# A change to a kernel

A Trainium2 kernel in raw Bass. Each change is traced through the code before it is run; then its result is given, and at the end why.

## The inputs

From the reference program:

~~~python
D_MODEL = 1024
BATCH = 1
SEQ = 512
DEPTH = 1
DEC_BATCH = 8
DEC_SEQ = 1
PAST_LEN = 4096
PAGE_SIZE = 128
N_META = 16
MIX_WIDTH = D_MODEL
SSM_WIDTH = MIX_WIDTH // 2
CONV_WIDTH = MIX_WIDTH - SSM_WIDTH
SSM_GROUP_CH = 16
SSM_GROUPS = SSM_WIDTH // SSM_GROUP_CH
SSM_STATE = 64
CONV_HEADS = 8
CONV_HEAD_DIM = CONV_WIDTH // CONV_HEADS
CONV_K = 3
N_EXPERTS = 32
TOP_K = 4
D_FF = D_MODEL
SWIGLU_LIMIT = 7.0
SWIGLU_ALPHA = 1.702
MOE_BLOCK = 128
EPS = 1e-5
DT_MIN = 1e-3
DT_MAX = 1e-1
kernel_name = "hymba_s5_shortconv_moe_step"
~~~

The reference program's inputs, by name, type and shape:

~~~text
x_prompt: float32 [1, 512, 1024]
x_sample: float32 [8, 1, 1024]
state_ssm_re: float32 [1, 8, 32, 64]
state_ssm_im: float32 [1, 8, 32, 64]
state_conv: float32 [1, 8, 2, 512]
meta_tokens: float32 [16, 1024]
norm_mix: float32 [1, 1024]
w_in: float32 [1, 1024, 2048]
ssm_a_re: float32 [1, 32, 64]
ssm_a_im: float32 [1, 32, 64]
ssm_log_dt: float32 [1, 32]
ssm_b_re: float32 [1, 32, 64, 16]
ssm_b_im: float32 [1, 32, 64, 16]
ssm_c_re: float32 [1, 32, 16, 64]
ssm_c_im: float32 [1, 32, 16, 64]
ssm_d: float32 [1, 512]
w_glu: float32 [1, 512, 512]
b_glu: float32 [1, 512]
conv_w: float32 [1, 3, 512]
norm_out_ssm: float32 [1, 512]
norm_out_conv: float32 [1, 512]
w_out: float32 [1, 1024, 1024]
norm_ffn: float32 [1, 1024]
w_router: float32 [1, 1024, 32]
b_router: float32 [1, 32]
w_gate_up: float32 [1, 32, 1024, 2048]
b_gate_up: float32 [1, 32, 2048]
w_down: float32 [1, 32, 1024, 1024]
b_down: float32 [1, 32, 1024]
norm_final: float32 [1024]
~~~

## The kernel

This version passes the check below. Parts that the changes do not touch are left out, as marked.

~~~python
import math
from contextlib import ExitStack
import concourse.bass as bass
from concourse import mybir
F32 = mybir.dt.float32
F32R = mybir.dt.float32r
BF16 = mybir.dt.bfloat16
I32 = mybir.dt.int32
U32 = mybir.dt.uint32
ALU = mybir.AluOpType
ACT = mybir.ActivationFunctionType
AX_X = mybir.AxisListType.X
P = 128
D = 1024
KD = D // P
# ... lines 16 to 21 left out
MT = W // P
# ... lines 23 to 33 left out
LIMIT = 7.0
ALPHA = 1.702
GATE_MAX = LIMIT / (1.0 + math.exp(-ALPHA * LIMIT))
# ... lines 37 to 41 left out
FINAL = TOP + 2 * LATE + 2
NPOS = FINAL + 1
# ... lines 44 to 46 left out
UNITS = 24
SWEEP = [(k, half) for k in range(4) for half in range(2)] + [(k, half) for half in range(2) for k in range(4, 8)]
LOADS = 8
# ... lines 50 to 75 left out
        bank = [ctx.enter_context(nc.psum_tensor(f"bank{i}", [P, 512], F32)) for i in range(8)]
        keep = {
            "x": sb(ctx, "x", [P, NT, D]),
            "ident": sb(ctx, "ident", [P, P]),
# ... lines 80 to 87 left out
                "cmix": sb(st, "cmix", [P, MT, TOK]),
# ... lines 89 to 98 left out
def mixer(nc, a, out, scratch, stack, sb, sem, bank, keep, mid):
    def buf(name, shape, dt=F32):
        return sb(stack, name, shape, dt)
    x, ident = keep["x"], keep["ident"]
# ... lines 103 to 248 left out
    def _(act):
# ... lines 250 to 260 left out
        def scale(i):
            n = rows(i)
            act.wait_ge(s["rstd"], 1 + sum(i >= hi for lo, hi in FIRST))
            nc.scalar.activation(xs[i][0:n], x[0:n, i, :], ACT.Copy, scale=ss[0:n, NT + i:NT + i + 1]).then_inc(s["xs"], 1)
# ... lines 265 to 283 left out
        for n, m in enumerate(ORDER):
# ... lines 285 to 288 left out
            if m < MT:
# ... lines 290 to 292 left out
                nc.scalar.activation(u_ch[:, m, 0, DEC0:YC], b1[:, NPROMPT - HALF:REST], ACT.Copy).then_inc(proj_free[n % 2], 1)
            else:
                dst = zg[:, m - 4, 2:2 + TOK]
                nc.scalar.activation(dst[:, 0:HALF], b0[:, 0:HALF], ACT.Copy)
                nc.scalar.activation(dst[:, HALF:TOK], b1[:, 0:REST], ACT.Copy).then_inc(proj_free[n % 2], 1)
        act.wait_ge(s["c_psum"], 1)
        act.wait_ge(s["k_psum"], 1)
        nc.scalar.activation(kT, bank[6][:], ACT.Copy).then_inc(s["k_sb"], 1)
        for j in range(8):
            if j == 2:
                act.wait_ge(s["k_psum"], 2)
                nc.scalar.activation(tkern, bank[6][:], ACT.Copy).then_inc(s["k_sb"], 1)
            act.wait_ge(s["pt_psum"], j + 1)
            r, q = j // 4, j % 4
            nc.scalar.activation(wb[:, r, 4 * q:4 * q + 4, :], bank[PT_BANK[j % 3]][:].rearrange("p (g n) -> p g n", g=4), ACT.Copy).then_inc(s["wb"], 1)
        for j in range(8):
            act.wait_ge(s["v_psum"], j + 1)
            nc.scalar.activation(v_sb[:, :, 2 * j:2 * j + 2, :],
                                 bank[4 + j % 2][:, 0:4 * UC].rearrange("p (g r c) -> p r g c", g=2, r=2), ACT.Copy).then_inc(s["v"], 1)
# ... lines 312 to 315 left out
        def y_out(j):
            g0 = j % 2 + 8 * (j // 2)
            act.wait_ge(s["y_psum"], j + 1)
            nc.scalar.activation(y_blk[:, :, :].rearrange("c t (g h) -> c g t h", h=GCH)[:, g0:g0 + 7:2],
                                 bank[4 + j % 2][0:YC, :].rearrange("c (g t h) -> c g t h", g=4, t=CH), ACT.Copy).then_inc(s["y_blk"], 1)
        def take_channels(m):
            for h in range(2):
                act.wait_ge(s["yt_psum"], 2 * m + h + 1)
                c0 = (2 * m + h) * 4 * YC
                nc.scalar.activation(y_ch[:, c0:c0 + 4 * YC], bank[6 + h][:, 0:4 * YC], ACT.Copy).then_inc(s["y_ch"], 1)
# ... lines 326 to 365 left out
    def _(pool):
        nc.gpsimd.memset(ident[:], 0.0).then_inc(pool_step, 1)
        pool.wait_ge(pool_step, 1)
        nc.gpsimd.affine_select(out=ident[:], in_=ident[:], compare_op=ALU.not_equal, fill=1.0, base=0,
                                pattern=[[-1, P]], channel_multiplier=1).then_inc(s["ident"], 1)
# ... lines 371 to 398 left out
    def _(pe):
        pe.wait_ge(s["ident"], 1)
        pe.wait_ge(norm_in, 16)
        nc.tensor.transpose(bank[0][:, 0:KD], prow[0:KD, :], ident[0:KD, 0:KD]).then_inc(s["prow_psum"], 1)
# ... lines 403 to 405 left out
        def x_transposes(p):
            i, b = FRONT[p], FBANK[p]
            n = rows(i)
            if i == 1:
                pe.wait_ge(s["xs_dve"], 1)
            else:
                pe.wait_ge(s["xs"], p)
            if p >= 3:
                pe.wait_ge(s["hT"], 2 * (p - 2))
            for k in range(KD):
                last = nc.tensor.transpose(bank[b + k // 4][:, (k % 4) * P:(k % 4) * P + n],
                                           xs[i][0:n, k * P:(k + 1) * P], ident[0:n, 0:n])
            last.then_inc(s["xT_psum"], 1)
# ... lines 419 to 421 left out
        nc.tensor.transpose(bank[1][:, 0:PC], prow[:], ident[0:PC, 0:PC]).then_inc(s["prow_psum"], 1)
# ... lines 423 to 616 left out
                nc.tensor.matmul(bank[2 * h + 1][:], mid["cmix"][:, m, 0:P], mid["w_out"][:, MT + m, h * 512:(h + 1) * 512],
                                 start=(m == 0), stop=(m == MT - 1))
        pe.wait_ge(s["glu_sig"], 2 * MT)
        pe.wait_ge(s["ysq"], MT + 1)
        token_sums(7, 300).then_inc(s["sums"], 1)
    @block.vector
    def _(dve):
        count = [0]
        def done(ins):
            count[0] += 1
            ins.then_inc(dve_step, 1)
            dve.wait_ge(dve_step, count[0])
# ... lines 629 to 645 left out
        def take_hT(p):
# ... lines 647 to 649 left out
            for q in range(2):
                tt(hT[:, 4 * q:4 * q + 4, i * P:i * P + n],
                   bank[b + q][:].rearrange("p (k t) -> p k t", k=4)[:, :, 0:n],
                   pcol[:, NM + 4 * q:NM + 4 * q + 4].unsqueeze(2).to_broadcast([P, 4, n]), ALU.mult).then_inc(s["hT"], 1)
# ... lines 654 to 666 left out
        nc.vector.tensor_copy(pcol[:, 0:KD], bank[0][:, 0:KD]).then_inc(s["pcol"], 1)
# ... lines 668 to 674 left out
        nc.vector.tensor_copy(pcol[:, KD:PC], bank[1][:, KD:PC]).then_inc(s["pcol"], 1)
# ... lines 676 to 687 left out
        mag, rho, kk, r, hh, h2, sn, vs, t0, t1, cs, er, ei, er2, ei2, nr, den, cr, ci = (sm[:, i, :] for i in range(19))
# ... lines 689 to 776 left out
        ap_q = [apow[:, c, 1:CH + 1, :].rearrange("p t g -> p g t").unsqueeze(3).to_broadcast(full) for c in range(2)]
        bb = [bbar[:, c].unsqueeze(2).to_broadcast(full) for c in range(2)]
        cc = [ct[:, c].unsqueeze(2).to_broadcast(full) for c in range(2)]
# ... lines 780 to 783 left out
        tt(p_sb[:, 0], p_sb[:, 0], w0, ALU.subtract)
# ... lines 785 to 790 left out
        tt(q_sb[:, 0], q_sb[:, 0], w0, ALU.subtract)
        stt(q_sb[:, 1], q_sb[:, 1], -1.0, w1, ALU.mult, ALU.subtract).then_inc(s["q_ready"], 1)
# ... lines 793 to 797 left out
        while have < NCH:
            n = min(have, NCH - have)
            hi = [rot[:, c, :, have - 1:have].to_broadcast([P, GP, n]) for c in range(2)]
# ... lines 801 to 834 left out
        done(tt(wv[1], wv[1], wv[3], ALU.subtract))
# ... lines 836 to 844 left out
        tt(sr, sr, wv[0], ALU.subtract)
# ... lines 846 to 850 left out
        ab = [apow[:, c, 1, :].unsqueeze(2).to_broadcast([P, GP, NDEC]) for c in range(2)]
# ... lines 852 to 900 left out
def loop_tables(stack, sb):
    return {
# ... lines 903 to 907 left out
        "one_b": sb(stack, "one_b", [P, 1], BF16),
        "bias": sb(stack, "bias", [P, 512], BF16),
        "pos_i": sb(stack, "pos_i", [P, NPOS], I32),
# ... lines 911 to 913 left out
        "zero": sb(stack, "zero", [P, 1]),
        "full": sb(stack, "full", [P, 1]),
        "upper": sb(stack, "upper", [P, 1]),
        "quarter": sb(stack, "quarter", [P, 1]),
        "idx_next": sb(stack, "idx_next", [P, 1], I32),
        "x_hi": sb(stack, "x_hi", [P, KD, P], F32R),
        "x_lo": sb(stack, "x_lo", [P, KD, P], F32R),
# ... lines 921 to 941 left out
def router(nc, a, scratch, stack, sb, sem, bank, keep, mid, tb):
    def buf(name, shape, dt=F32):
        return sb(stack, name, shape, dt)
    x, ident = keep["x"], keep["ident"]
    ymix, cmix, w_out = mid["ymix"], mid["cmix"], mid["w_out"]
    xg, onehot = loop_views(mid)[0], loop_views(mid)[1]
    sq = buf("sq", [P, MT, TOK])
    gffn = buf("gffn", [P, D])
    hf = buf("hf", [P, 2, D])
    xT = buf("xT", [P, 2, KD, P])
    w_r = buf("w_r", [P, KD, E])
# ... lines 953 to 980 left out
    count = buf("count", [E, 1])
    pos_rank_i = buf("pos_rank_i", [P, NPOS], I32)
    pos_rank = buf("pos_rank", [P, NPOS])
# ... lines 984 to 990 left out
    at_pos = buf("at_pos", [E, NPOS], BF16)
# ... lines 992 to 996 left out
    before = buf("before", [E, 1])
# ... lines 998 to 1007 left out
    keep["landed"] = [sem(f"landed{j}") for j in range(LOADS)]
    keep["loop"] = {n: sem("e_" + n) for n in "onehot idx x_in xT_psum x_hi x_lo w_hi w_lo sel_psum bias_used".split()}
# ... lines 1010 to 1024 left out
    unit0 = keep["ring_lo"][:, :, :].rearrange("p (k u) (f n) -> p k u f n", k=KD, f=2)[:, 0, :, 0, :]
# ... lines 1026 to 1033 left out
    def _(sp):
        sp.dma_start(w_r[:], a["w_router"][0].rearrange("(k p) e -> p k e", p=P)).then_inc(s["wr_in"], 16)
        sp.dma_start(b_r[:], a["b_router"].to_broadcast([P, E])).then_inc(s["wr_in"], 16)
        sp.dma_start(gffn[:], a["norm_ffn"].to_broadcast([P, D])).then_inc(s["gffn_in"], 16)
# ... lines 1038 to 1057 left out
        for j in range(6, LOADS):
            weight_load(sp, a, keep, mid, 0, j).then_inc(keep["landed"][j], 16)
    @block.gpsimd
    def _(pool):
# ... lines 1062 to 1076 left out
        g.iota(pos_rank_i[:, FINAL:NPOS], pattern=[[0, 1]], base=E - 1, channel_multiplier=0)
# ... lines 1078 to 1080 left out
        done(g.memset(tb["one_b"][:], 1.0))
# ... lines 1082 to 1084 left out
        for q in range(3):
            done(g.tensor_copy(bparts[:, q], bq[:]))
            if q < 2:
                done(g.tensor_tensor(bq[:], bq[:], bparts[:, q], ALU.subtract))
# ... lines 1089 to 1096 left out
        pool.wait_ge(e["idx"], 1)
# ... lines 1098 to 1100 left out
    def _(act):
        count = [0]
        def near_rsqrt(out, half, v, signal):
            count[0] += 1
            nc.scalar.activation(half, v, ACT.Ln).then_inc(s["act_step"], 1)
            act.wait_ge(s["act_step"], count[0])
            nc.scalar.activation(out, half, ACT.Exp, scale=-0.5).then_inc(signal, 1)
        def take_xT(q):
# ... lines 1109 to 1112 left out
            for c in range(2):
                nc.scalar.activation(xT[:, q % 2, 4 * c:4 * c + 4, 0:n],
                                     bank[4 + c][:].rearrange("p (k t) -> p k t", k=4)[:, :, 0:n], ACT.Copy).then_inc(s["xT"], 1)
        def take_strips(q):
            n = rows(TILES[q])
            act.wait_ge(s["logits"], 2 * q + 1)
            nc.scalar.activation(lT[:, 0:n], bank[6][:, 0:n], ACT.Copy).then_inc(s["xT"], 1)
# ... lines 1120 to 1134 left out
        def spread(q):
            act.wait_ge(s["gates"], q + 1)
            nc.scalar.activation(gate4[:, q], gate[:, TILES[q], :].unsqueeze(1).to_broadcast([P, P // E, E]), ACT.Copy).then_inc(s["gate4"], 1)
        def take_bias(j):
            i, h = TILES[j // 2], j % 2
            act.wait_ge(s["bd_psum"], j + 1)
            nc.scalar.activation(x[0:rows(i), i, h * 512:(h + 1) * 512], bank[BD_BANK[j]][0:rows(i), :], ACT.Copy).then_inc(keep["bd_sb"], 1)
# ... lines 1142 to 1164 left out
        nc.scalar.activation(gT[:, 0:Q * P], bank[0][:], ACT.Copy).then_inc(s["gT"], 1)
# ... lines 1166 to 1171 left out
        nc.scalar.preload_act_table(ACT.Gelu_apprx_sigmoid)
# ... lines 1173 to 1175 left out
        nc.scalar.activation(gT[:, Q * P:NT * P], bank[3][:, 0:P], ACT.Copy).then_inc(s["gT"], 1)
# ... lines 1177 to 1179 left out
        nc.scalar.activation(tb["w_hi0"][:, 0, :].rearrange("p (u n) -> p u n", u=2), unit0, ACT.Copy).then_inc(e["w_hi"], 1)
        for j in range(2 * Q, 2 * NT):
            take_bias(j)
        for h in range(2):
            act.wait_ge(*((s["gT_psum"], 3), (e["xT_psum"], 1))[h])
            nc.scalar.activation(tb["x_hi"][:, 4 * h:4 * h + 4, :].rearrange("p k t -> p (k t)"), bank[XT_BANK[h]][:], ACT.Copy).then_inc(e["x_hi"], 1)
    @block.tensor
    def _(pe):
# ... lines 1188 to 1207 left out
        def x_transposes(q):
            i, n = TILES[q], rows(TILES[q])
            pe.wait_ge(s["x_new"], 2 * q + 2)
            if q >= 1:
                pe.wait_ge(s["xT"], 3 * q - 1)
            for k in range(KD):
                last = nc.tensor.transpose(bank[4 + k // 4][:, (k % 4) * P:(k % 4) * P + n],
                                           x[0:n, i, k * P:(k + 1) * P], ident[0:n, 0:n])
            last.then_inc(s["xT_psum"], 1)
        def strips(q):
# ... lines 1218 to 1222 left out
            for k in range(KD):
# ... lines 1224 to 1251 left out
        for q in range(1, NT):
            if q == 1:
                project(1, 0)
                project(1, 1, {(0, 3): lambda: x_transposes(0)})
            elif q == 2:
                project(2, 0, {(0, 1): lambda: strips(0), (0, 3): lambda: logits(0), (1, 1): lambda: x_transposes(1),
                               (1, 3): lambda: (ranks_before(0), ranks(0))})
                project(2, 1, {(0, 1): lambda: strips(1), (0, 3): lambda: logits(1), (1, 3): lambda: (ranks_before(1), ranks(1))})
            else:
                project(q, 0, {(0, 3): lambda: x_transposes(q - 1), (1, 1): lambda: strips(q - 1), (1, 3): lambda: logits(q - 1)})
                project(q, 1, {(0, 3): lambda: (ranks_before(q - 1), ranks(q - 1))})
        x_transposes(Q)
        pe.wait_ge(s["gate4"], Q)
        for q in range(Q):
            last = nc.tensor.transpose(bank[0][:, q * P:(q + 1) * P], gate4[:, q].rearrange("p c e -> p (c e)"), ident[:])
# ... lines 1267 to 1288 left out
        nc.tensor.transpose(bank[3][:, 0:P], gate4[:, Q].rearrange("p c e -> p (c e)"), ident[:]).then_inc(s["gT_psum"], 1)
        pe.wait_ge(s["extra"], 1)
        nc.tensor.matmul(bank[7][:, 200:200 + NPOS], expert_b[:].to_broadcast([E, P]), at_pos[:], start=True, stop=True)
# ... lines 1292 to 1296 left out
        for c, lhs in enumerate((expert_b[:].to_broadcast([E, P]), ones_b[0:E, :], first_b[:].to_broadcast([E, P]))):
# ... lines 1298 to 1303 left out
        for h in range(2):
            for k in range(4 * h, 4 * h + 4):
                last = nc.tensor.transpose(bank[XT_BANK[h]][:, (k % 4) * P:(k % 4 + 1) * P], xg[:, k * P:(k + 1) * P], ident[:])
# ... lines 1307 to 1309 left out
        for c, b in enumerate((0, 2, 1, 3)):
            last = nc.tensor.matmul(bank[b][:], tb["one_b"][32 * c:32 * c + 3, 0:1].to_broadcast([3, P]),
# ... lines 1312 to 1314 left out
    def _(dve):
# ... lines 1316 to 1331 left out
        dve.wait_ge(keep["sums"], 1)
# ... lines 1333 to 1337 left out
        v.tensor_reduce(fold[:], ident[:].rearrange("p (c e) -> p e c", c=P // E), AX_X, ALU.add)
# ... lines 1339 to 1341 left out
        def tables():
            dve.wait_ge(s["tabs"], 1)
            v.tensor_copy(tb["iota_s"][:], iota_i[:])
            v.tensor_copy(tb["iota_h"][:].rearrange("p (h c) -> p h c", h=2), iota_i[:, 0:S_SLOTS].unsqueeze(1).to_broadcast([P, 2, S_SLOTS]))
# ... lines 1346 to 1351 left out
            v.memset(tb["zero"][:], 0.0)
            v.memset(tb["full"][:], float(P))
            v.tensor_copy(tb["iota_q"][:].rearrange("p (c s) -> p c s", c=4), iota_i[:, 0:Q_SLOTS].unsqueeze(1).to_broadcast([P, 4, Q_SLOTS]))
            v.tensor_scalar(tb["upper"][:], tokv[:, 0:1], S_SLOTS - 0.5, None, ALU.is_gt)
            v.tensor_scalar(tb["quarter"][:], tokv[:, 0:1], Q_SLOTS - 0.5, None, ALU.is_gt)
# ... lines 1357 to 1360 left out
            for c in (2, 3):
                done(v.scalar_tensor_tensor(out=tb["quarter"][:], in0=tokv[:, 0:1], scalar=c * Q_SLOTS - 0.5, in1=tb["quarter"][:], op0=ALU.is_gt, op1=ALU.add))
            v.tensor_tensor(order_col[:], order_col[:], tokv[0:E, 0:1], ALU.subtract)
            v.tensor_tensor(order_row[:], order_row[:], tb["iota_s"][0:E, 0:E], ALU.subtract)
            v.tensor_scalar(tb["spare"][:], tokv[:, 0:1], float(TOK), None, ALU.add)
            done(v.tensor_copy(slotval[:, :, :, 0, 1], tokv[:, 0:1].unsqueeze(2).to_broadcast([P, NT, E])))
# ... lines 1367 to 1391 left out
        def pick_experts(q):
# ... lines 1393 to 1400 left out
            done(v.tensor_tensor(eqk[:], iota_e.unsqueeze(2).to_broadcast([P, E, TOPK]),
                                 topf[:, i, 0:TOPK].unsqueeze(1).to_broadcast([P, E, TOPK]), ALU.is_equal))
# ... lines 1403 to 1407 left out
            v.tensor_tensor(gate[:, i, :], lg[:, i, :], top[:, i, 0:1].to_broadcast([P, E]), ALU.subtract).then_inc(s["sub"], 1)
        def slot_rows(lo, hi):
            return v.scalar_tensor_tensor(out=onehot[:, lo:hi, :], in0=rank[:, lo:hi, 0:1].to_broadcast([P, hi - lo, P]), scalar=tb["zero"][:, 0:1],
                                          in1=tb["iota_s"][:].unsqueeze(1).to_broadcast([P, hi - lo, P]), op0=ALU.subtract, op1=ALU.is_equal)
# ... lines 1412 to 1426 left out
        def gate_parts(q):
            i = TILES[q]
            left = gate
            for c in range(3):
                part = slotval[:, i, :, 1, c]
                done(v.tensor_copy(part, left[:, i, :]))
                if c < 2:
                    done(v.tensor_tensor(rest[:, i, :], left[:, i, :], part, ALU.subtract))
                    left = rest
        def positions():
            dve.wait_ge(s["count_psum"], 1)
            v.scalar_tensor_tensor(out=key_row[:], in0=bank[6][0:E, 300:300 + E], scalar=float(E), in1=order_row[:], op0=ALU.mult, op1=ALU.add)
            v.tensor_copy(count[:], bank[6][0:E, 240:241])
# ... lines 1440 to 1446 left out
            done(v.scalar_tensor_tensor(out=left_over[:], in0=cap[:, 0:1], scalar=-float(Q_SLOTS), in1=count[:], op0=ALU.mult, op1=ALU.add))
# ... lines 1448 to 1450 left out
        def overflow_tables():
# ... lines 1452 to 1455 left out
            v.tensor_copy(tb["pos_i"][:], bank[7][:, 200:200 + NPOS])
            done(v.tensor_copy(before[:], bank[7][0:E, NT * E + 1:NT * E + 2]))
            v.tensor_scalar(begun[:], nth[0:E, 0:NB], before[:, 0:1], None, ALU.is_ge)
            v.tensor_tensor(first_b[:], cap[:, 0:1], before[:], ALU.subtract)
# ... lines 1460 to 1467 left out
            v.tensor_tensor(tb["w_lo0"][:, 0, :].rearrange("p (u n) -> p u n", u=2), unit0,
                            tb["w_hi0"][:, 0, :].rearrange("p (u n) -> p u n", u=2).bitcast(F32), ALU.subtract).then_inc(e["w_lo"], 1)
            for h in range(2):
                dve.wait_ge(e["x_hi"], h + 1)
                c = slice(4 * h, 4 * h + 4)
                last = v.tensor_tensor(tb["x_lo"][:, c, :].rearrange("p k t -> p (k t)"), bank[XT_BANK[h]][:],
                                       tb["x_hi"][:, c, :].rearrange("p k t -> p (k t)").bitcast(F32), ALU.subtract)
# ... lines 1475 to 1479 left out
        v.tensor_tensor(w_r[:], w_r[:], keep["pcol"][:, PC_NF:PC_NF + KD].unsqueeze(2).to_broadcast([P, KD, E]), ALU.mult).then_inc(s["wr"], 1)
# ... lines 1481 to 1510 left out
        v.tensor_scalar(tb["idx_next"][:], sel0[:], MISS, tb["spare"][:, 0:1], ALU.add, ALU.min).then_inc(e["idx"], 1)
        gates(Q)
        overflow_tables()
def experts(nc, a, out, scratch, stack, sb, sem, bank, keep, mid, tb, landed):
    def buf(name, shape, dt=F32):
        return sb(stack, name, shape, dt)
    ident = keep["ident"]
# ... lines 1518 to 1521 left out
    h_hi = buf("h_hi", [P, KD, P], F32R)
    h_lo = buf("h_lo", [P, KD, P], F32R)
    x_s = buf("x_s", [P, MT, P])
    h_s = buf("h_s", [P, MT, P])
# ... lines 1526 to 1529 left out
    g_sb, u_sb, h_sb = (cflat[:, c * 512:(c + 1) * 512] for c in range(3))
    idx_next, zero = tb["idx_next"], tb["zero"]
# ... lines 1532 to 1542 left out
    t0 = {n: v[1] for n, v in keep["spent"].items()}
# ... lines 1544 to 1546 left out
    s = {n: sem("e_" + n) for n in (
        "w_used sel clip sig h hT_psum h_hi h_lo "
        "y_sb y_stored y_out y_free curd turns".split())}
    s.update(keep["loop"])
    block = stack.enter_context(nc.Block())
    gu = ring_lo[:, :, :].rearrange("p (k u) (f n) -> p k u f n", k=KD, f=2)
# ... lines 1553 to 1578 left out
    def _(sp):
# ... lines 1580 to 1587 left out
        def load_behind_wide(e, q, lq, small=False):
            (bias_rows_small if small else bias_rows)(e, q)
            for j in range(LOADS):
                sp.wait_ge(s["w_lo"], UNITS * lq + (4, 8, 14, 16, 18, 20, 22, 24)[j])
                weight_load(sp, a, keep, mid, e, j).then_inc(landed[j], 16)
        def load_behind_small(e, q, sq, small=False):
            (bias_rows_small if small else bias_rows)(e, q)
            for j in range(LOADS):
                sp.wait_ge(t["s_used"], t0["s_used"] + LOADS * sq + (j + 1))
# ... lines 1597 to 1610 left out
        sp.dma_start(gfin, a["norm_final"].unsqueeze(0).to_broadcast([P, D])).then_inc(t["g_in"], 16)
        overflow(sp, lambda b: load_behind_small(over_expert(sp, b), b + NPOS, b + (EARLY + LATE + 1), True))
        sp.wait_ge(t["sums"], t0["sums"] + 1)
# ... lines 1614 to 1616 left out
        for q, i in enumerate(TILES):
# ... lines 1618 to 1620 left out
            elif i < NT - 1:
# ... lines 1622 to 1628 left out
    def _(pool):
        pool.sem_inc(s["y_out"], 1)
        def gather(q, parts=1):
            pool.wait_ge(s["idx"], q + 1)
# ... lines 1633 to 1636 left out
        def scatter(q, side, parts=1):
            pool.wait_ge(s["y_sb"], q + 1)
            pool.sem_inc(s["turns"], 1)
            nc.gpsimd.indirect_dma_start(row_parts["acc", parts], bass.IndirectOffsetOnAxis(ap=row_cur[:, side:side + 1].bitcast(U32), axis=0),
# ... lines 1641 to 1645 left out
        def over(b):
            gather(b + NPOS + 1, 4)
            scatter(b + NPOS, 0, 4)
            added(b + NPOS)
# ... lines 1650 to 1690 left out
        gather(NPOS, 4)
# ... lines 1692 to 1695 left out
        pool.sem_inc(t["sums"], 1)
    @block.scalar
    def _(act):
        def split(loads, lq, j, first=False):
            if j >= 16 and j % 2 == 0:
                act.wait_ge(landed[j // 2 - 4], 16 * loads)
            elif j < 16 and SWEEP[j][1] == 0 and SWEEP[j][0] % 2 == 0:
                act.wait_ge(landed[SWEEP[j][0] // 2], 16 * loads)
            if not first:
                act.wait_ge(s["w_used"], UNITS * lq + (j + 1 - SLOTS))
            nc.scalar.activation(high(j), raw(j), ACT.Copy).then_inc(s["w_hi"], 1)
        def take_x(q):
            act.wait_ge(s["xT_psum"], q + 1)
            for h in range(2):
                nc.scalar.activation(x_hi[:, 4 * h:4 * h + 4, :].rearrange("p k t -> p (k t)"), bank[6 + h][:], ACT.Copy).then_inc(s["x_hi"], 1)
        def take_x_small(q):
            act.wait_ge(s["xT_psum"], q + 1)
            nc.scalar.activation(x_s[:, :, :].rearrange("p j t -> p (j t)"), bank[6][:], ACT.Copy).then_inc(t["x_s"], 1)
        def take_x_quarter(q):
            act.wait_ge(s["xT_psum"], q + 1)
            nc.scalar.activation(x_s[:, 0:2, :].rearrange("p j t -> p (j t)"), bank[6][:, 0:256], ACT.Copy).then_inc(t["x_s"], 1)
        def gated(q, lq, half):
            act.wait_ge(s["w_used"], UNITS * lq + (12, 16)[half])
            if half == 1:
                act.wait_ge(s["h"], 2 * q + 1)
            nc.scalar.activation(g_sb, bank[2 * half][:], ACT.Gelu_apprx_sigmoid).then_inc(s["sig"], 1)
        def take_h(q, half):
            act.wait_ge(s["hT_psum"], 2 * q + half + 1)
            nc.scalar.activation(h_hi[:, 4 * half:4 * half + 4, :].rearrange("p k t -> p (k t)"), bank[6 + half][:], ACT.Copy).then_inc(s["h_hi"], 1)
        def take_y(q, side, banks, widths):
            act.wait_ge(s["y_out"], q + 1)
            act.wait_ge(s["curd"], q + 1)
            for h, (b, n) in enumerate(zip(banks, widths)):
                last = nc.scalar.activation(yo[:, h * 512:h * 512 + n], bank[b][:, 0:n], ACT.Copy, scale=gate_cur[:, side:side + 1])
            last.then_inc(s["y_sb"], 1)
            act.wait_ge(s["y_sb"], q + 1)
            act.sem_inc(s["y_free"], 1)
        def wide(q, side, lq, next_parts, loads):
            for j in range(SLOTS, UNITS):
                if j == 17:
                    gated(q, lq, 0)
                elif j == 20:
                    take_h(q, 0)
                elif j == 21:
                    gated(q, lq, 1)
                elif j == 23:
                    take_h(q, 1)
                split(loads, lq, j)
            if next_parts == 2:
                take_x_small(q + 1)
            else:
                split(loads + 1, lq + 1, 0)
                take_x(q + 1)
                for j in range(1, SLOTS):
                    split(loads + 1, lq + 1, j)
            act.wait_ge(s["w_used"], UNITS * lq + UNITS)
# ... lines 1752 to 1770 stand in the diff
            act.wait_ge(t["s_used"], t0["s_used"] + LOADS * sq + LOADS)
            take_y(q + 1, 1 - side, [3], [256])
        def small(q, side, sq, loads, lq=None):
            for half in range(2):
                if half == 0:
                    act.wait_ge(t["s_first"], t0["s_first"] + sq + 1)
                else:
                    act.wait_ge(t["s_used"], t0["s_used"] + LOADS * sq + 4)
                c = slice(256 * half, 256 * half + 256)
                nc.scalar.activation(g_sb[:, c], bank[2 * half][:, 0:256], ACT.Gelu_apprx_sigmoid).then_inc(s["sig"], 1)
                act.wait_ge(s["hT_psum"], 2 * q + half + 1)
                nc.scalar.activation(h_s[:, 2 * half:2 * half + 2, :].rearrange("p j t -> p (j t)"), bank[5][:, c], ACT.Copy).then_inc(s["h_hi"], 1)
            if lq is not None:
                split(loads + 1, lq, 0)
                split(loads + 1, lq, 1)
                take_x(q + 1)
                split(loads + 1, lq, 2)
                split(loads + 1, lq, 3)
            act.wait_ge(t["s_used"], t0["s_used"] + LOADS * sq + LOADS)
            take_y(q, side, [4], [512])
            if lq is None:
                take_x_quarter(q + 1)
# ... lines 1793 to 1805 stand in the diff
        act.sem_inc(s["y_free"], 1)
        for j in range(1, SLOTS):
            split(1, 0, j, first=True)
        wide(0, 0, 0, 1, 1)
        wide(1, 1, 1, 2, 2)
        with act.Fori(0, EARLY - 1) as i:
            small(2 * i + 2, 0, i, 2 * i + 3, i + 2)
            wide(2 * i + 3, 1, i + 2, 2, 2 * i + 4)
        small(TOP - 2, 0, EARLY - 1, TOP - 1, EARLY + 1)
# ... lines 1815 to 1820 left out
        overflow(act, lambda b: quarter(b + NPOS, b + (EARLY + LATE + 2)))
# ... lines 1822 to 1838 left out
    def _(pe):
        def select(e, q):
            pe.wait_ge(s["onehot"], q + 1)
            for i in range(NT):
                last = nc.tensor.matmul(bank[7][:, 0:6], onehot[:, i, :], tb["slotval"][:, i, bass.ds(e, 1), :, :].rearrange("p a b c -> p (a b c)"),
                                        start=(i == 0), stop=(i == NT - 1))
            last.then_inc(s["sel_psum"], 1)
        def x_transposes(q, parts):
            pe.wait_ge(s["x_in"], 16 * q + 16)
            for k in range(KD // parts):
                last = nc.tensor.transpose(bank[6 + k // 4][:, (k % 4) * P:(k % 4 + 1) * P], xg[:, k * P:(k + 1) * P], ident[:])
            last.then_inc(s["xT_psum"], 1)
        def h_transposes(q, half):
            pe.wait_ge(s["h"], 2 * q + half + 1)
            for k in range(4):
                c = 2 * P * (k // 2) + k % 2
                last = nc.tensor.transpose(bank[6 + half][:, k * P:(k + 1) * P], h_sb[:, c:c + 2 * P - 1:2], ident[:])
            last.then_inc(s["hT_psum"], 1)
        def products(lq, j):
            k, half = SWEEP[j] if j < 16 else (0, 0)
            v_hi, v_lo, k, b = (x_hi, x_lo, k, 2 * half) if j < 16 else (h_hi, h_lo, j - 16, 4)
            pe.wait_ge(s["w_lo"], UNITS * lq + (j + 1))
            for first, (v, part) in ((True, (v_hi, high)), (False, (v_hi, low)), (False, (v_lo, high))):
                for u in range(2):
                    last = nc.tensor.matmul(bank[b + u][:], v[:, k, :], part(j)[:, u, :], start=(j == 16 and first),
                                            stop=(k == KD - 1 and part is high and not first))
            last.then_inc(s["w_used"], 1)
        def set_bias(q):
            pe.wait_ge(t["bias_in"], 64 * q + (t0["bias_in"] + 64))
            for c, b in enumerate((0, 2, 1, 3)):
# ... lines 1869 to 1879 stand in the diff
            pe.wait_ge(t["bias_in"], 64 * q + (t0["bias_in"] + 64))
            for c in (0, 2, 1, 3):
                half, u = c // 2, c % 2
                last = nc.tensor.matmul(bank[2 * half][64 * u:64 * u + 64, :], tb["one_b"][32 * c:32 * c + 3, 0:1].to_broadcast([3, 64]),
                                        tb["bias"][32 * c:32 * c + 3, :], start=True, stop=False)
            last.then_inc(s["bias_used"], 1)
        def wide(q, lq, e_next, next_parts):
            pe.wait_ge(s["x_lo"], lq + 1)
            for j in range(UNITS):
                if j == 6:
                    select(e_next, q + 1)
                if j == 14:
                    h_transposes(q, 0)
                if j == 16:
                    pe.wait_ge(s["h_lo"], 2 * lq + 1)
                    pe.wait_ge(s["y_free"], q + 1)
                if j == 18:
                    pe.wait_ge(s["idx"], q + 2)
                    h_transposes(q, 1)
                if j == 20:
                    pe.wait_ge(s["h_lo"], 2 * lq + 2)
                    x_transposes(q + 1, next_parts)
                    if next_parts == 1:
                        set_bias(q + 1)
                    else:
                        set_bias_small(q + 1)
# ... lines 1906 to 1932 stand in the diff
                quarter_down(k, bank[3])
# ... lines 1934 to 1947 stand in the diff
        def quarter_down(k, sums):
            for c in range(4):
                last = nc.tensor.matmul(sums[32 * c:32 * c + 32, 0:256], h_s[:, k % 2, 32 * (k // 2):32 * (k // 2) + 32],
                                        ring_hi[:, k, 256 * c:256 * c + 256], start=(k == 0), stop=(k == KD - 1))
            if k == 0:
                last.then_inc(t["s_first"], 1)
            elif k % 2 == 1:
                last.then_inc(t["s_used"], 1)
        def small_gate_up(sq, half, k):
            for u in range(2):
                last = nc.tensor.matmul(bank[2 * half][64 * u:64 * u + 64, :], x_s[:, k % 4, 64 * (k // 4):64 * (k // 4) + 64],
                                        gu[:, k, :, half, 256 * u:256 * u + 256], start=False, stop=(k == KD - 1))
            if half == 0 and k == KD - 1:
                last.then_inc(t["s_first"], 1)
            if half == 1 and k % 2 == 1:
                last.then_inc(t["s_used"], 1)
        def small_down(k):
            half, u0, c = k // 4, (k % 4) // 2, k % 2
            for u in range(2):
                last = nc.tensor.matmul(bank[4][64 * u:64 * u + 64, :], h_s[:, 2 * half + c, 64 * u0:64 * u0 + 64],
                                        ring_hi[:, k, 512 * u:512 * u + 512], start=(k == 0), stop=(k == KD - 1))
            if k % 2 == 1:
                last.then_inc(t["s_used"], 1)
        def small_h_transposes(q, half):
            pe.wait_ge(s["h"], 2 * q + half + 1)
            for c in range(2):
                o = 256 * half + c * P
                last = nc.tensor.transpose(bank[5][:, o:o + P], h_sb[:, 256 * half + c:256 * half + 255 + c:2], ident[:])
            last.then_inc(s["hT_psum"], 1)
        def quarter(q, sq, loads, e_next):
            pe.wait_ge(t["x_s"], t0["x_s"] + sq + 1)
# ... lines 1979 to 1989 stand in the diff
                    pe.wait_ge(landed[4 + k // 2], 16 * loads)
                quarter_down(k, bank[4])
            pe.wait_ge(s["idx"], q + 2)
            x_transposes(q + 1, 4)
        def small(q, sq, loads, e_next, next_parts):
            pe.wait_ge(t["x_s"], t0["x_s"] + sq + 1)
            for k, half in SWEEP:
                if half == 0 and k % 2 == 0:
                    pe.wait_ge(landed[k // 2], 16 * loads)
                if half == 1 and k == 7:
                    pe.wait_ge(s["y_free"], q + 1)
                    small_h_transposes(q, 0)
                small_gate_up(sq, half, k)
                if half == 0 and k == 1:
                    select(e_next, q + 1)
            pe.wait_ge(s["h_hi"], 2 * q + 1)
            for k in range(KD):
# ... lines 2007 to 2010 left out
                if k == 4:
                    pe.wait_ge(s["h_hi"], 2 * q + 2)
                if k == 4 and next_parts == 1:
                    pe.wait_ge(s["idx"], q + 2)
                    x_transposes(q + 1, 1)
                    set_bias(q + 1)
                small_down(k)
            if next_parts == 4:
# ... lines 2019 to 2025 stand in the diff
        with pe.Fori(0, EARLY - 1) as i:
            small(2 * i + 2, i, 2 * i + 3, expert_at(pe, 2 * i + 3), 1)
            wide(2 * i + 3, i + 2, expert_at(pe, 2 * i + 4), 2)
        small(TOP - 2, EARLY - 1, TOP - 1, expert_at(pe, TOP - 1), 1)
        wide(TOP - 1, EARLY + 1, expert_at(pe, TOP), 1)
        wide_with_rest(TOP, EARLY + 2, EARLY, expert_at(pe, REST_OF_TOP), expert_at(pe, TOP + 2))
        with pe.Fori(0, LATE) as i:
            small(2 * i + (TOP + 2), i + (EARLY + 1), 2 * i + (TOP + 2), expert_at(pe, 2 * i + (TOP + 3)), 1)
# ... lines 2034 to 2037 left out
    def _(dve):
        v = nc.vector
        def pick(e, base, parts):
            slots = tb[{1: "iota_s", 2: "iota_h", 4: "iota_q"}[parts]]
            v.scalar_tensor_tensor(out=onehot, in0=tb["rank"][:, :, bass.ds(e, 1)].to_broadcast([P, NT, P]), scalar=base,
                                   in1=slots[:].unsqueeze(1).to_broadcast([P, NT, P]),
                                   op0=ALU.subtract, op1=ALU.is_equal).then_inc(s["onehot"], 1)
        def take_slots(q, parts):
# ... lines 2046 to 2050 left out
            else:
                v.tensor_scalar(idx_next[:], sel[:, 0:1], MISS, tb["spare"][:, 0:1], ALU.add, ALU.min).then_inc(s["idx"], 1)
        def part_row(sq, parts):
            dve.wait_ge(t["row"], t0["row"] + sq + 1)
            v.tensor_scalar(idx_next[:], row_f[:], float(parts), tb["upper" if parts == 2 else "quarter"][:, 0:1], ALU.mult, ALU.add).then_inc(s["idx"], 1)
        def keep_slots(q, side):
            v.tensor_copy(row_cur[:, side:side + 1], idx_next[:])
            v.tensor_copy(gate_cur[:, side:side + 1], sel[:, 1:2]).then_inc(s["curd"], 1)
            dve.wait_ge(s["curd"], q + 1)
        def split(lq, j):
            dve.wait_ge(s["w_hi"], UNITS * lq + (j + 1))
            v.tensor_tensor(low(j), raw(j), high(j).bitcast(F32), ALU.subtract).then_inc(s["w_lo"], 1)
        def take_x(lq):
            for h in range(2):
                dve.wait_ge(s["x_hi"], 2 * lq + h + 1)
                c = slice(4 * h, 4 * h + 4)
                last = v.tensor_tensor(x_lo[:, c, :].rearrange("p k t -> p (k t)"), bank[6 + h][:],
                                       x_hi[:, c, :].rearrange("p k t -> p (k t)").bitcast(F32), ALU.subtract)
            last.then_inc(s["x_lo"], 1)
        def take_h(q, half):
            dve.wait_ge(s["h_hi"], 2 * q + half + 1)
            c = slice(4 * half, 4 * half + 4)
            v.tensor_tensor(h_lo[:, c, :].rearrange("p k t -> p (k t)"), bank[6 + half][:],
                            h_hi[:, c, :].rearrange("p k t -> p (k t)").bitcast(F32), ALU.subtract).then_inc(s["h_lo"], 1)
        def swiglu(q, lq, half):
            dve.wait_ge(s["w_used"], UNITS * lq + (12, 16)[half])
            v.tensor_scalar(u_sb, bank[2 * half + 1][:], LIMIT + 1.0, 1.0 - LIMIT, ALU.min, ALU.max).then_inc(s["clip"], 1)
            dve.wait_ge(s["clip"], 2 * q + half + 1)
            dve.wait_ge(s["sig"], 2 * q + half + 1)
            v.scalar_tensor_tensor(out=h_sb, in0=g_sb, scalar=GATE_MAX, in1=u_sb, op0=ALU.min, op1=ALU.mult).then_inc(s["h"], 1)
        def small_swiglu(q, half):
            c = slice(256 * half, 256 * half + 256)
            dve.wait_ge(s["sig"], 2 * q + half + 1)
            v.tensor_scalar(u_sb[:, c], bank[2 * half][:, 256:512], LIMIT + 1.0, 1.0 - LIMIT, ALU.min, ALU.max).then_inc(s["clip"], 1)
            dve.wait_ge(s["clip"], 2 * q + half + 1)
            v.scalar_tensor_tensor(out=h_sb[:, c], in0=g_sb[:, c], scalar=GATE_MAX, in1=u_sb[:, c], op0=ALU.min, op1=ALU.mult).then_inc(s["h"], 1)
        def next_slots(q, side, parts, sq, blocks_back=2):
            if blocks_back == 1:
                dve.wait_ge(s["y_out"], q + 1)
            elif blocks_back == 2:
                dve.wait_ge(s["y_out"], q)
            keep_slots(q, side)
            take_slots(q + 1, parts)
            if parts > 1:
                part_row(sq, parts)
        def wide(q, side, lq, e_next, next_parts, next_sq=None, blocks_back=2):
            pick(e_next, zero[:, 0:1], next_parts)
            for j in range(SLOTS, UNITS):
                if j == 11:
                    next_slots(q, side, next_parts, next_sq, blocks_back)
                elif j == 17:
                    swiglu(q, lq, 0)
                elif j == 20:
                    take_h(q, 0)
                elif j == 21:
                    swiglu(q, lq, 1)
                elif j == 23:
                    take_h(q, 1)
# ... lines 2109 to 2114 left out
        def final_small(q, side, sq, e_next, base):
            pick(e_next, base, 4)
            next_slots(q, side, 4, sq + 1)
            small_swiglu(q, 0)
            small_swiglu(q, 1)
        def small(q, side, lq, e_next):
            pick(e_next, zero[:, 0:1], 1)
            next_slots(q, side, 1, None)
            small_swiglu(q, 0)
            small_swiglu(q, 1)
            split(lq, 0)
            split(lq, 1)
# ... lines 2127 to 2157 stand in the diff
        dve.wait_ge(s["sel_psum"], 1)
        v.tensor_reduce(sel[:], bank[6][:, 208:214].rearrange("p (a c) -> p a c", a=2), AX_X, ALU.add).then_inc(s["sel"], 1)
        for j in range(1, SLOTS):
            split(0, j)
        wide(0, 0, 0, expert_at(dve, 1), 1, blocks_back=0)
        wide(1, 1, 1, expert_at(dve, 2), 2, 0)
        with dve.Fori(0, EARLY - 1) as i:
            small(2 * i + 2, 0, i + 2, expert_at(dve, 2 * i + 3))
            wide(2 * i + 3, 1, i + 2, expert_at(dve, 2 * i + 4), 2, i + 1)
# ... lines 2167 to 2174 left out
        count = [0]
        def done(ins):
            count[0] += 1
            ins.then_inc(t["step"], 1)
            dve.wait_ge(t["step"], t0["step"] + count[0])
# ... lines 2180 to 2220 left out
~~~

## The check

Each version is built for the chip and then run in the instruction-level simulator with its race detector on. The run must end, and the outputs must be finite and agree with the reference within bounds. A version can fail by a data race, a semaphore race, a deadlock, NaN or inf, wrong values, a read of memory that it has not written, or a refusal by the build. The simulator fills memory that was never written with NaN and refuses most reads of bytes that still belong to an earlier tile.

## Change 1, to the kernel above

~~~diff
--- before.py
+++ after.py
@@ -1752,19 +1752,26 @@
             take_y(q, side, [4, 5], [512, 512])
         def wide_with_rest(q, side, lq, sq, loads):
             for j in range(SLOTS, UNITS):
-                if j == 17:
+                if j == 15:
+                    take_x_quarter(q + 1)
+                elif j == 17:
                     gated(q, lq, 0)
                 elif j == 20:
                     take_h(q, 0)
                 elif j == 21:
-                    gated(q, lq, 1)
+                    act.wait_ge(t["s_used"], t0["s_used"] + LOADS * sq + 4)
+                    act.wait_ge(s["h"], 2 * q + 1)
+                    nc.scalar.activation(g_sb[:, 0:256], bank[5][:, 0:256], ACT.Gelu_apprx_sigmoid).then_inc(s["sig"], 2)
+                    act.wait_ge(s["w_used"], UNITS * lq + 16)
+                    act.wait_ge(s["h"], 2 * q + 3)
+                    nc.scalar.activation(g_sb, bank[2][:], ACT.Gelu_apprx_sigmoid).then_inc(s["sig"], 1)
                 elif j == 22:
-                    take_x_quarter(q + 1)
+                    act.wait_ge(s["hT_psum"], 2 * q + 3)
+                    nc.scalar.activation(h_s[:, 0:2, :].rearrange("p j t -> p (j t)"), bank[1][:, 0:256], ACT.Copy).then_inc(s["h_hi"], 2)
                 elif j == 23:
-                    take_h(q, 1)
+                    act.wait_ge(s["hT_psum"], 2 * q + 4)
+                    nc.scalar.activation(h_hi[:, 4:8, :].rearrange("p k t -> p (k t)"), bank[7][:], ACT.Copy).then_inc(s["h_hi"], 1)
                 split(loads, lq, j)
-            act.wait_ge(s["h"], 2 * q + 2)
-            quarter_hidden(q + 1, sq, bank[1])
             act.wait_ge(s["w_used"], UNITS * lq + UNITS)
             take_y(q, side, [4, 5], [512, 512])
             take_x_small(q + 2)
@@ -1793,13 +1800,11 @@
             else:
                 split(loads + 1, lq, 4)
                 split(loads + 1, lq, 5)
-        def quarter_hidden(q, sq, turned):
+        def quarter(q, sq):
             act.wait_ge(t["s_used"], t0["s_used"] + LOADS * sq + 4)
             nc.scalar.activation(g_sb[:, 0:256], bank[0][:, 0:256], ACT.Gelu_apprx_sigmoid).then_inc(s["sig"], 2)
             act.wait_ge(s["hT_psum"], 2 * q + 2)
-            nc.scalar.activation(h_s[:, 0:2, :].rearrange("p j t -> p (j t)"), turned[:, 0:256], ACT.Copy).then_inc(s["h_hi"], 2)
-        def quarter(q, sq):
-            quarter_hidden(q, sq, bank[5])
+            nc.scalar.activation(h_s[:, 0:2, :].rearrange("p j t -> p (j t)"), bank[5][:, 0:256], ACT.Copy).then_inc(s["h_hi"], 2)
             act.wait_ge(t["s_used"], t0["s_used"] + LOADS * sq + LOADS)
             take_y(q, 0, [4], [256])
             take_x_quarter(q + 1)
@@ -1869,11 +1874,11 @@
                 last = nc.tensor.matmul(bank[b][:], tb["one_b"][32 * c:32 * c + 3, 0:1].to_broadcast([3, P]),
                                         tb["bias"][32 * c:32 * c + 3, :], start=True, stop=False)
             last.then_inc(s["bias_used"], 1)
-        def set_bias_quarter(q):
+        def set_bias_quarter(q, sums, idle):
             pe.wait_ge(t["bias_in"], 64 * q + (t0["bias_in"] + 64))
-            nc.tensor.transpose(bank[1][:, 0:P], ident[:], ident[:])
+            nc.tensor.transpose(idle[:, 0:P], ident[:], ident[:])
             for c in range(4):
-                last = nc.tensor.matmul(bank[0][32 * c:32 * c + 32, :], tb["one_b"][32 * c:32 * c + 3, 0:1].to_broadcast([3, 32]),
+                last = nc.tensor.matmul(sums[32 * c:32 * c + 32, :], tb["one_b"][32 * c:32 * c + 3, 0:1].to_broadcast([3, 32]),
                                         tb["bias"][32 * c:32 * c + 3, :], start=True, stop=False)
             last.then_inc(s["bias_used"], 1)
         def set_bias_small(q):
@@ -1906,27 +1911,32 @@
                 products(lq, j)
         def wide_with_rest(q, lq, sq, e_rest, e_next):
             pe.wait_ge(s["x_lo"], lq + 1)
+            select(e_rest, q + 1)
             for j in range(UNITS):
-                if j == 6:
-                    select(e_rest, q + 1)
+                if j == 9:
+                    pe.wait_ge(s["idx"], q + 2)
+                    pe.wait_ge(s["y_free"], q + 1)
+                    x_transposes(q + 1, 4)
+                    set_bias_quarter(q + 1, bank[5], bank[4])
+                if j == 11:
+                    pe.wait_ge(t["x_s"], t0["x_s"] + sq + 1)
+                for k in {11: (0, 1), 12: (2,), 13: (3,), 14: (4, 5), 15: (6, 7)}.get(j, ()):
+                    quarter_gate_up(k, bank[5])
                 if j == 14:
                     h_transposes(q, 0)
                 if j == 16:
                     pe.wait_ge(s["h_lo"], 2 * lq + 1)
-                    pe.wait_ge(s["y_free"], q + 1)
-                    pe.wait_ge(s["idx"], q + 2)
-                    x_transposes(q + 1, 4)
-                    set_bias_quarter(q + 1)
+                    pe.wait_ge(s["h"], 2 * q + 3)
+                    quarter_h_transposes(bank[1])
                 if j == 18:
-                    h_transposes(q, 1)
-                    pe.wait_ge(t["x_s"], t0["x_s"] + sq + 1)
-                    for k in range(KD):
-                        quarter_gate_up(k)
-                        if k == 5:
-                            pe.wait_ge(s["h_lo"], 2 * lq + 2)
-                            select(e_next, q + 2)
+                    pe.wait_ge(s["h"], 2 * q + 4)
+                    for k in range(4):
+                        c = 2 * P * (k // 2) + k % 2
+                        last = nc.tensor.transpose(bank[7][:, k * P:(k + 1) * P], h_sb[:, c:c + 2 * P - 1:2], ident[:])
+                    last.then_inc(s["hT_psum"], 1)
                 if j == 20:
-                    quarter_h_transposes(q + 1, bank[1])
+                    pe.wait_ge(s["h_lo"], 2 * lq + 2)
+                    select(e_next, q + 2)
                 products(lq, j)
             pe.wait_ge(s["h_hi"], 2 * q + 4)
             for k in range(KD):
@@ -1934,14 +1944,13 @@
             pe.wait_ge(s["idx"], q + 3)
             x_transposes(q + 2, 2)
             set_bias_small(q + 2)
-        def quarter_gate_up(k):
+        def quarter_gate_up(k, sums):
             for c in range(4):
-                last = nc.tensor.matmul(bank[0][32 * c:32 * c + 32, :], x_s[:, k % 2, 32 * (k // 2):32 * (k // 2) + 32],
+                last = nc.tensor.matmul(sums[32 * c:32 * c + 32, :], x_s[:, k % 2, 32 * (k // 2):32 * (k // 2) + 32],
                                         gu[:, k, :, c // 2, 256 * (c % 2):256 * (c % 2) + 256], start=False, stop=(k == KD - 1))
             if k % 2 == 1:
                 last.then_inc(t["s_used"], 1)
-        def quarter_h_transposes(q, turned):
-            pe.wait_ge(s["h"], 2 * q + 2)
+        def quarter_h_transposes(turned):
             for c in range(2):
                 last = nc.tensor.transpose(turned[:, c * P:(c + 1) * P], h_sb[:, c:c + 2 * P - 1:2], ident[:])
             last.then_inc(s["hT_psum"], 2)
@@ -1979,11 +1988,12 @@
             for k in range(KD):
                 if k % 2 == 0:
                     pe.wait_ge(landed[k // 2], 16 * loads)
-                quarter_gate_up(k)
+                quarter_gate_up(k, bank[0])
                 if k == 1:
                     select(e_next, q + 1)
             pe.wait_ge(s["y_free"], q + 1)
-            quarter_h_transposes(q, bank[5])
+            pe.wait_ge(s["h"], 2 * q + 2)
+            quarter_h_transposes(bank[5])
             pe.wait_ge(s["h_hi"], 2 * q + 2)
             for k in range(KD):
                 if k % 2 == 0:
@@ -2019,7 +2029,7 @@
                 pe.wait_ge(s["idx"], q + 2)
                 x_transposes(q + 1, 4)
         def over(b):
-            set_bias_quarter(b + NPOS)
+            set_bias_quarter(b + NPOS, bank[0], bank[1])
             quarter(b + NPOS, b + (EARLY + LATE + 2), b + NPOS, over_expert(pe, b + 1))
         wide(0, 0, expert_at(pe, 1), 1)
         wide(1, 1, expert_at(pe, 2), 2)
@@ -2127,31 +2137,38 @@
             take_x(lq)
             for j in range(2, SLOTS):
                 split(lq, j)
-        def quarter_swiglu(q):
-            dve.wait_ge(s["sig"], 2 * q + 2)
-            v.tensor_scalar(u_sb[:, 0:256], bank[0][:, 256:512], LIMIT + 1.0, 1.0 - LIMIT, ALU.min, ALU.max).then_inc(s["clip"], 2)
-            dve.wait_ge(s["clip"], 2 * q + 2)
+        def quarter_swiglu(sums, count):
+            dve.wait_ge(s["sig"], count)
+            v.tensor_scalar(u_sb[:, 0:256], sums[:, 256:512], LIMIT + 1.0, 1.0 - LIMIT, ALU.min, ALU.max).then_inc(s["clip"], 2)
+            dve.wait_ge(s["clip"], count)
             v.scalar_tensor_tensor(out=h_sb[:, 0:256], in0=g_sb[:, 0:256], scalar=GATE_MAX, in1=u_sb[:, 0:256], op0=ALU.min, op1=ALU.mult).then_inc(s["h"], 2)
         def wide_with_rest(q, side, lq, sq, e_rest, e_next):
             pick(e_rest, tb["full"][:, 0:1], 4)
+            next_slots(q, side, 4, sq)
             for j in range(SLOTS, UNITS):
-                if j == 11:
-                    next_slots(q, side, 4, sq)
-                elif j == 17:
+                if j == 17:
                     swiglu(q, lq, 0)
                 elif j == 20:
                     take_h(q, 0)
+                    quarter_swiglu(bank[5], 2 * q + 3)
                 elif j == 21:
-                    swiglu(q, lq, 1)
+                    dve.wait_ge(s["w_used"], UNITS * lq + 16)
+                    dve.wait_ge(s["h"], 2 * q + 3)
+                    v.tensor_scalar(u_sb, bank[3][:], LIMIT + 1.0, 1.0 - LIMIT, ALU.min, ALU.max).then_inc(s["clip"], 1)
+                    dve.wait_ge(s["clip"], 2 * q + 4)
+                    dve.wait_ge(s["sig"], 2 * q + 4)
+                    dve.wait_ge(s["hT_psum"], 2 * q + 3)
+                    v.scalar_tensor_tensor(out=h_sb, in0=g_sb, scalar=GATE_MAX, in1=u_sb, op0=ALU.min, op1=ALU.mult).then_inc(s["h"], 1)
+                    pick(e_next, zero[:, 0:1], 2)
                 elif j == 23:
-                    take_h(q, 1)
+                    dve.wait_ge(s["h_hi"], 2 * q + 4)
+                    v.tensor_tensor(h_lo[:, 4:8, :].rearrange("p k t -> p (k t)"), bank[7][:],
+                                    h_hi[:, 4:8, :].rearrange("p k t -> p (k t)").bitcast(F32), ALU.subtract).then_inc(s["h_lo"], 1)
                 split(lq, j)
-            pick(e_next, zero[:, 0:1], 2)
             next_slots(q + 1, 1 - side, 2, sq + 1)
-            quarter_swiglu(q + 1)
         def quarter(q, sq, e_next, base):
             pick(e_next, base, 4)
-            quarter_swiglu(q)
+            quarter_swiglu(bank[0], 2 * q + 2)
             next_slots(q, 0, 4, sq + 1, blocks_back=1)
         def over(b):
             quarter(b + NPOS, b + (EARLY + LATE + 2), over_expert(dve, b + 1), tb["over_base"][:, bass.ds(b + 1, 1)])
~~~

### Trace

1. Hunks in order.
 - ACT `wide_with_rest`: `take_x_quarter(q + 1)` moves from j=22 to j=15. At j=21 come a quarter Gelu from `bank[5]` (`sig` +2) and then the half-1 Gelu from `bank[2]` (+1). j=22 copies `bank[1]` to `h_s` (`h_hi` +2), and j=23 copies `bank[7]` to `h_hi[:, 4:8]` (+1).
 - ACT `quarter`: `quarter_hidden` is folded in.
 - PE `set_bias_quarter`, `quarter_gate_up`: the bank becomes an argument. `quarter_h_transposes` loses its `h` wait.
 - PE `wide_with_rest`: `select(e_rest)` before the loop; x transposes and bias at j=9; gate/up at j=11 to 15; quarter h transposes to `bank[1]` at j=16; half-1 transposes to `bank[7]` at j=18; `select(e_next)` at j=20.
 - PE `quarter`, `over`: new arguments, and an explicit `h` wait.
 - DVE: `quarter_swiglu(sums, count)`; `next_slots` before the loop; quarter work at j=20; reordered half 1 and `pick` at j=21.

2. Names. `quarter_hidden` has its two printed callers replaced. In `over`, `bank[0], bank[1]` restore the old banks. `quarter` waits `h` at `2 * q + 2` before the transposes, as the helper did. In DVE `quarter`, `quarter_swiglu(bank[0], 2 * q + 2)` gives the old counts. The PE helpers defined below `wide_with_rest` exist before it is called.

3. Counters through the merged block, starting at 2q. `sig`: 2q+1 (half 0), 2q+3 (quarter), 2q+4 (half 1). `clip` and `h` follow the same sequence on DVE, `hT_psum` on PE (one at j=14, two at 16, one at 18), `h_hi` on ACT (j=20, 22, 23). Each has one producing engine, and every new wait names one of these values. All end at 2q+4, which block q+2 expects. `s_used` gains 4 from gate/up and 4 from `quarter_down`, eight per block.

4. Start of the block. Does the early `select` hit a live `bank[7]`? PE first waits `pe.wait_ge(s["x_lo"], lq + 1)`. DVE raises it after its reads of banks 6 and 7, themselves behind ACT's `x_hi`. The `onehot` value comes from `pick(e_rest, ...)` placed before `next_slots`, so DVE does not wait for a select whose pick it has yet to issue. `x_lo` itself belongs to the tail of the preceding wide block; those DVE lines (2109 to 2114) are left out, but the old PE code had the same first wait and the old DVE body no `take_x` either.

5. Does the early `next_slots` overwrite `idx_next` while gather q reads it? `take_slots` needs the new selection (its wait line is left out), and that selection follows `x_lo`, thus `xT_psum`, thus `x_in` for q. Gather q is finished. The side's `row_cur` and `gate_cur` are protected by `dve.wait_ge(s["y_out"], q)`, an earlier scatter. It needs nothing from this block.

6. PE at j=9 waits `idx` q+2 (raised before DVE's loop) and `y_free` q+1 (raised by `take_y(q-1)`, before this block on ACT). So banks 4 and 5 are free for the idle transpose and the bias. `bank[6]` has been free since `x_lo`. The half-0 sums in banks 0 and 1 stay open; none of the inserted starts targets them. The bias uses four separate column quadrants of bank 5, each with `start=True`, so each group clears only its own zero region as the Trainium skill's PSUM page states. SP lines ordering the rest block's bias rows are left out; the wait guards the read.

7. PE at j=11 waits `x_s`, raised by ACT before split 15. The printed small path splits 0 to 5 ahead, giving SLOTS = 6. ACT split 14 then needs `w_used` at 9 beyond 24·lq; PE has completed products 0 to 10, giving 11. ACT reaches `take_x_quarter`. This wait also puts ACT's read of `bank[6]` before `h_transposes(q, 0)` overwrites it at j=14.

8. Gate/up weights. k=0,1 at j=11 and 2,3 by j=13 belong to loads 0 and 1. k=4,5 at j=14 are load 2, awaited by ACT at unit 8; k=6,7 at j=15 are load 3, awaited at unit 10. PE saw `w_lo` past those units, so all have landed.

9. Earlier `s_used` may release SP to overwrite raw weights. Load 0 is released after units 0 to 3; load 1 after 4 to 7. Load 2 covers units 8, 9, 12, 13, and products(13) waited for `w_lo` 14. Load 3 covers 10, 11, 14, 15: its release comes at j=15 before products(15) waits for split 15. Can the load overwrite `raw(15)` while it is being read?

10. PE at j=14 had already waited `h` at 2q+1, raised by DVE's `swiglu(q, lq, 0)` at its j=17, behind splits 15 and 16 in that queue. The skill's TensorE page calls the ACT and DVE queues strict FIFO, and the VectorE page describes a drain after each op. More directly, DVE split 15 waited `w_hi` 16, so ACT's read is complete; the swiglu's second instruction starts only after the `clip` completion of a later op. The suspicion closes. Loads 4 to 7 are released by `quarter_down`, after product 23.

11. Cycle check at j=14 to 16. DVE's swiglu needs splits through 16; ACT split 16 needs `w_used` 11, and PE has 14. PE then runs products 14 and 15 and waits at 16 for `h_lo` and `h` 2q+3. ACT splits 17 to 20 need at most `w_used` 15, available. ACT j=21 finds `s_used` +4 and raises `sig` 2q+3; DVE j=20 raises `h` 2q+3. ACT's next waits, `w_used` 16 and `h` 2q+3, are then met, giving `sig` 2q+4.

12. PE passes j=16 and raises `hT_psum` 2q+3. DVE at j=21 waits for that before rewriting `h_sb`, so the quarter's transposes have read it. The earlier write of `h_sb[:, 0:256]` follows `take_h(q, 0)`, hence the half-0 transposes. `g_sb` is rewritten only after `h` 2q+1 and 2q+3; `u_sb` only after `h` 2q+3.

13. PE reaches j=18 with `w_lo` 18 already available and waits `h` 2q+4, which DVE raises without product 16 or 17. ACT split 22 needs `w_used` 17, met by product 16. ACT j=23 needs `hT_psum` 2q+4 from j=18. DVE j=23 needs `h_hi` 2q+4, and splits 21 and 22 are ahead of that on ACT. PE at j=20 gets `h_lo`. No cycle remains.

14. Banks late in the block. `bank[5]` is overwritten at product 16 after both its readers (Gelu via `sig`, clip via `h` 2q+3); `start` is true for both banks there. `bank[1]` is free because half 0's clip preceded `h` 2q+1. `bank[7]` is rewritten by `select(e_next)` only after `h_lo`, so after ACT and DVE read it. `bank[3]` takes the quarter's down sums after `h` 2q+4. `bank[2]` and `bank[0]` are read before `set_bias_small`.

15. `h_s` is complete when `h_hi` reaches 2q+4, the wait before `quarter_down`. `pick(e_next)` at j=21 overwrites `onehot` after the first selection was consumed; `select(e_next, q + 2)` waits for its own count. `x_s` is rewritten for q+2 only after ACT waited for all gate/up `s_used`.

16. Weighing: the riskiest access is the reload of load 3 at j=15 against split 15, closed by the `h` wait inside `h_transposes(q, 0)`. The next is bank 5, closed by `pe.wait_ge(s["h"], 2 * q + 3)`. The left-out SP and Pool order is the residual risk. The forecast is a pass.

Verdict before the run: it passes the check (chance of passing: 80 in 100).

### Result

The version passed the check. It also gave the right result on a Trainium2 chip.

## Why change 1 passed

A near version failed with a data race:

~~~text
RaceCondition: Single-core race (core 0)
WRITE(cmix) without proper synchronization with prior op READ(cmix) which is DVE instruction #959, but this WRITE is only synchronized with DVE instructions through #958.
Prior Instruction I-7723 : DVE TensorScalarPtr out=[dt.float32@cmix_set+1024:[[2144, 128], [1, 256]]] in=[dt.float32@cmix_set:[[2144, 128], [1, 256]], 6.999953128303318, dt.float32@cmix_set+512:[[2144, 128], [1, 256]]] op0=AluOpType.min reverse0=False op1=AluOpType.mult reverse1=False apply_transpose=False is_tensor_scalar_addr=False is_scalar_tensor_tensor=True is_tensor_tensor_scan=False negate_second_output=False  update:S[e_h]+=2
[cut]
~~~

From that version to this one:

~~~diff
--- before.py
+++ after.py
@@ -2154,4 +2154,5 @@
                 elif j == 21:
                     dve.wait_ge(s["w_used"], UNITS * lq + 16)
+                    dve.wait_ge(s["h"], 2 * q + 3)
                     v.tensor_scalar(u_sb, bank[3][:], LIMIT + 1.0, 1.0 - LIMIT, ALU.min, ALU.max).then_inc(s["clip"], 1)
                     dve.wait_ge(s["clip"], 2 * q + 4)
~~~

The tight place is the scratch shared by three SwiGLU pieces on the Vector engine. After `quarter_swiglu(bank[5], 2 * q + 3)` reads `u_sb[:, 0:256]`, the half-1 clip at j == 21 rewrites all of `u_sb`. `dve.wait_ge(s["h"], 2 * q + 3)` orders them: `h` is 2q+1 after half 0, and the quarter's multiply adds 2 on completion.

The near version differs only by lacking that wait. Its message names the prior reader, I-7723. That instruction has `op0=AluOpType.min`, reads at `cmix_set` and `cmix_set+512`, writes at `cmix_set+1024` and updates `S[e_h]+=2`. This is the quarter multiply, with `g_sb`, `u_sb` and `h_sb` as the 512-column slices of `cflat`. The writer is cut off; it is likely the half-1 `tensor_scalar` into `u_sb`, since the Scalar engine's rewrite of `g_sb` has its own `act.wait_ge(s["h"], 2 * q + 3)`. "Only through #958" fits the quarter's `clip` wait, which covers the clip but not the multiply, #959.

The deciding rule comes from the message: queue order on the Vector engine does not order a write after an earlier read; a completion wait or an explicit drain must. The quarter's own clip is safe through `sig` 2q+3, which follows the Scalar engine's wait for `h` 2q+1.

The trace in hindsight. Step 12 decided it: it named the wait that the near version lacked, though step 16 ranked the load 3 release and bank 5 as riskier.

Step 12 is false in "`u_sb` only after `h` 2q+3": the block rewrites `u_sb` twice after half 0. The quarter clip comes after `h` 2q+1, by way of `sig` 2q+3; only the half-1 clip waits for 2q+3.

Other counts recompute: split 14 needs `w_used` 9, split 20 needs 15, split 22 needs 17, and all five counters end at 2q+4.

Steps 4, 5, 6 and 9 rested partly on left-out lines (tail of the preceding wide block, slot taking, bias and reload order). Step 7 inferred SLOTS = 6. The passing run settles these for the simulator; the chip run shows only right values.

To carry over. When a third piece of work is interleaved through scratch shared by two halves, check each rewrite for a wait on the completion of the last reader, even when reader and writer share the Vector engine; a wait on the step before that reader does not cover it.
